# A change to a kernel

A Trainium2 kernel in Tile. Each change is traced through the code before it is run; then its result is given, and at the end why.

## The inputs

From the reference program:

~~~python
D_MODEL = 1024
BATCH = 1
SEQ = 512
DEPTH = 1
DEC_BATCH = 8
DEC_SEQ = 8
PAST_LEN = 1024
PAGE_SIZE = 128
N_DA_HEADS = 4
DA_DK = 64
DA_DV = 128
DA_WIDTH = N_DA_HEADS * DA_DV
QK_WIDTH = N_DA_HEADS * 2 * DA_DK
N_SG_GROUPS = 4
SG_CH = (D_MODEL - DA_WIDTH) // N_SG_GROUPS
SG_WIDTH = N_SG_GROUPS * SG_CH
CHUNK = 128
IN_WIDTH = 2 * QK_WIDTH + DA_WIDTH + 2 * SG_WIDTH
MIX_WIDTH = DA_WIDTH + SG_WIDTH
N_BUCKETS = 32
MAX_DISTANCE = 128
Q_BLOCK = 128
N_EXPERT_GROUPS = 4
EXPERTS_PER_GROUP = 4
N_EXPERTS = N_EXPERT_GROUPS * EXPERTS_PER_GROUP
TOP_K_IN_GROUP = 2
D_EXPERT = 512
N_MOD = 6
EPS = 1e-6
kernel_name = "hymba_diffattn_gmlp_hmoe_step"
_first_inputs = setup_inputs
_narrow_inputs = setup_inputs
~~~

The reference program's inputs, by name, type and shape:

~~~text
x_prompt: float32 [1, 512, 1024]
x_sample: float32 [8, 8, 1024]
c_prompt: float32 [1, 1024]
c_sample: float32 [8, 1024]
cache_k: float32 [80, 1, 128, 4, 128]
cache_v: float32 [80, 1, 128, 4, 128]
page_table: int32 [8, 8]
w_ada: float32 [1, 1024, 6144]
b_ada: float32 [1, 6144]
w_in: float32 [1, 1024, 2560]
w_o: float32 [1, 1024, 1024]
lam_q1: float32 [1, 64]
lam_k1: float32 [1, 64]
lam_q2: float32 [1, 64]
lam_k2: float32 [1, 64]
g_subln: float32 [1, 128]
rel_bias: float32 [32, 4]
g_sg_ln: float32 [1, 4, 128]
b_sg_ln: float32 [1, 4, 128]
w_s: float32 [1, 4, 128, 128]
b_s: float32 [1, 4, 128]
w_rg: float32 [1, 1024, 4]
b_rg: float32 [1, 4]
w_re: float32 [1, 1024, 16]
b_re: float32 [1, 16]
w_gate: float32 [1, 16, 1024, 512]
w_up: float32 [1, 16, 1024, 512]
w_down: float32 [1, 16, 512, 1024]
g_final: float32 [1024]
~~~

## The kernel

This version passes the check below. Parts that the changes do not touch are left out, as marked.

~~~python
import math
from contextlib import ExitStack
import numpy as np
import concourse.bass as bass
import concourse.tile as tile
from concourse import mybir
from concourse._compat import with_exitstack
F32 = mybir.dt.float32
F32R = mybir.dt.float32r
I32 = mybir.dt.int32
AF = mybir.ActivationFunctionType
ALU = mybir.AluOpType
AX = mybir.AxisListType
PSUM = bass.MemoryType.PSUM
DRAM = bass.MemoryType.DRAM
D = 1024
NTOK = 576
EPS = 1e-6
LAM_INIT = 0.8 - 0.6 * math.exp(-0.3 * 0)
NEG = -1e30
WLEN = 1160
W0P = 776
NBIG = 4
NSMALL = 9
NSTAT = 2 * NBIG + NSMALL
NOVER = 24
NJOB = NSTAT + NOVER
AHEAD = 10
HURRY = 4
MAX_EXACT = 16
def _bucket(n):
    n = np.maximum(n, 0)
    nf = np.maximum(n, 1).astype(np.float32)
    large = MAX_EXACT + (np.log(nf / np.float32(MAX_EXACT)) / np.float32(np.log(128 / MAX_EXACT))
                         * np.float32(32 - MAX_EXACT)).astype(np.int32)
    large = np.minimum(large, 31)
    return np.where(n < MAX_EXACT, n, large)
class _Cols:
    def __init__(self):
        self.parts = []
        self.at = {}
# ... lines 42 to 46 left out
        self.at[name] = (self.n, self.n + a.shape[1], a.shape[0])
        self.parts.append(full)
        self.n += a.shape[1]
def _constants():
# ... lines 51 to 74 left out
    c.add("iota_j", np.tile(np.arange(NOVER), (128, 1)))
    row = 128 * np.arange(5)[None] + i[:, None]
    c.add("pair", np.concatenate([row + 1, row + NTOK + 1], 1))
# ... lines 78 to 105 left out
def step_kernel(ctx, tc, a, dbg=None):
    nc = tc.nc
    (x_prompt, x_sample, c_prompt, c_sample, cache_k, cache_v, page_table, w_ada, b_ada, w_in, w_o,
     lam_q1, lam_k1, lam_q2, lam_k2, g_subln, rel_bias, g_sg_ln, b_sg_ln, w_s, b_s, w_rg, b_rg,
     w_re, b_re, w_gate, w_up, w_down, g_final, consts, start,
     y_prompt, y_sample, nk_prompt, nv_prompt, nk_sample, nv_sample, nsgv_sample) = a
    V, A, G, S = nc.vector, nc.scalar, nc.gpsimd, nc.sync
    keep = tc.keep_in_program_order
    def pool(name, bufs=1, stack=ctx, **kw):
        return stack.enter_context(tc.tile_pool(name=name, bufs=bufs, **kw))
    front, early, decode, first = (ctx.enter_context(ExitStack()) for _ in range(4))
# ... lines 117 to 119 left out
    def ring(p, n, tag):
        return lambda name, dt=F32: p.tile([128, n], dt, tag=tag, name=name)
    page = ring(pool("rc", 5), 1024, "c")
    half = ring(pool("rt", 6), 512, "t")
    small_tiles = pool("rs", 4)
    mid = pool("mid")
    pslot = ring(pool("rp", 7, front, side="right"), 2048, "p")
# ... lines 127 to 133 stand in the diff
    def open_banks(**n):
        banks.close()
        kinds.clear()
        for kind, bufs in n.items():
            kinds[kind] = pool("p" + kind, bufs, banks, space=PSUM, reuse_waits="tile")
# ... lines 139 to 142 left out
    def rows_of(row, n, parts=128):
        return bass.AP(tensor=row.tensor, offset=row.offset, ap=[[0, parts], [1, n]])
    blob = con.tile([128, _CONST.shape[1]], F32, name="blob")
    startt = vslot("startt")
    def C(name):
        table, at = (startt, _AT_START) if name in _AT_START else (blob, _AT)
        lo, hi, rows = at[name]
        return table[:rows, lo:hi]
    clock, loaded, done, pinned = 0.0, 0.0, {}, False
    def on_pe(op, out, a, *rest, **kw):
# ... lines 153 to 157 left out
        if pinned:
            keep(ins)
# ... lines 160 to 166 left out
    def in_turn(*streams):
        nonlocal clock
        live = [[g, 0.0] for g in streams]
        while live:
            ready = [done.get(s[1], math.inf) if not isinstance(s[1], float) else s[1] for s in live]
            n = next((n for n, t in enumerate(ready) if t <= clock), None)
            if n is None:
                clock = min(ready)
                assert clock < math.inf, [s[1] for s in live]
                continue
            try:
                wait = next(live[n][0])
                live[n][1] = clock + wait if isinstance(wait, (int, float)) else wait
            except StopIteration:
                del live[n]
    crow = page("crow")[:9]
    A.dma_start(crow[0:1], c_prompt)
    A.dma_start(crow[1:9], c_sample)
    S.dma_start(blob, consts)
    xin = []
    for t in range(4):
        xin.append(wpage("x"))
# ... lines 189 to 195 stand in the diff
                    bass.AP(tensor=row.tensor, offset=row.offset, ap=[[0, 32], [256, 4], [1, 128]]))
    ident, ones = C("ident"), C("ones")
    mhalf = con.tile([128, 8], F32, name="mhalf")
    G.memset(mhalf, -0.5)
    def rsqrt(src, parts, n, scale):
        t = tiny([128, 8], "rsq")
        V.tensor_scalar(t[:parts, :n], src, scale, EPS, op0=ALU.mult, op1=ALU.add)
        r = tiny([128, 8], "rsr")
        G.tensor_tensor(r[:parts, :n], t[:parts, :n], mhalf[:parts, :n], op=ALU.pow)
# ... lines 205 to 207 left out
        return V.tensor_tensor(l, raw, h, op=ALU.subtract)
# ... lines 209 to 213 left out
    ce = tiny([128, 72], "ce", bufs=1)
    A.activation(ce, pc[:, :72], AF.Exp, scale=-1.0)
    V.tensor_scalar(ce, ce, 1.0, None, op0=ALU.add)
    V.reciprocal(ce, ce)
    V.tensor_tensor(cT[:, :, 0:9], pc[:, :72].rearrange("p (k r) -> p k r", k=8),
                    ce.rearrange("p (k r) -> p k r", k=8), op=ALU.mult)
    def ada_rows(pm, n, tile_of):
        for k in range(8):
            for g in range(4):
                T.matmul(pm[32 * g:32 * g + 32, :n], cT[:, k, :], tile_of(k)[:, g * n:(g + 1) * n],
# ... lines 224 to 240 stand in the diff
        if j < 3:
            pt = bank("w")
            for c in range(2):
                T.transpose(pt[:, c * 128:(c + 1) * 128], ms[:, c * 128:(c + 1) * 128], ident)
            V.tensor_copy(modT[:, j].rearrange("p (g c) -> p g c", c=2),
                          pt[:, :256].rearrange("p (c g r) -> p g c r", c=2, g=4)[:, :, :, 0])
    MOD = {"g1": 0, "sh2": 1, "sc2": 2, "g2": 3}
    def load_mod(m, nm, sample):
        row = modd[MOD[nm], 0:1, :]
        S.dma_start(m, bass.AP(tensor=row.tensor, offset=row.offset + 1024, ap=[[1024, 8], [0, 8], [1, 1024]])
                    if sample else rows_of(row, 1024))
        return m
    xT = [vslot("xT"), vslot("xT")]
    for t in range(4):
        sq = page("sq")
        ss = tiny([128, 1], "ss")
        A.activation(sq, xin[t], AF.Square, accum_out=ss)
        V.tensor_scalar(xin[t], xin[t], rsqrt(ss, 128, 1, 1.0 / D), None, op0=ALU.mult)
        for k2 in range(2):
            pb = bank("w")
            for k in range(4):
                T.transpose(pb[:, k * 128:(k + 1) * 128], xin[t][:, (4 * k2 + k) * 128:(4 * k2 + k + 1) * 128], ident)
# ... lines 263 to 266 left out
    ss = tiny([128, 1], "ss")
    A.activation(sq[:64], xs, AF.Square, accum_out=ss[:64])
    V.tensor_scalar(xs, xs, rsqrt(ss[:64], 64, 1, 1.0 / D), None, op0=ALU.mult)
    pxs = bank("w")
    for k in range(8):
        T.transpose(pxs[:, k * 64:(k + 1) * 64], xs[:, k * 128:(k + 1) * 128], ident[:64, :64])
    h1s = half("h1s").rearrange("p (k b q) -> p k b q", k=8, b=8)
    V.tensor_copy(h1s, pxs.rearrange("p (k b q) -> p k b q", k=8, b=8))
    shT = ph.tile([128, 8, 9], F32, name="shT")
    scT = ph.tile([128, 8, 9], F32, name="scT")
# ... lines 277 to 290 stand in the diff
        T.transpose(pt[:, :128], ms, ident)
        pv = pt[:, :128].rearrange("p (j k r) -> p j k r", j=2, k=2)
        ks = slice(2 * q, 2 * q + 2)
        V.tensor_copy(shT[:, ks, :], pv[:, 0, :, 0:9])
        V.tensor_scalar(scT[:, ks, :], pv[:, 1, :, 0:9], 1.0, None, op0=ALU.add)
        yield
    def modulate(q):
        if q % 2 == 0:
            hh.append(pslot("h1h", F32R))
            hl.append(pslot("h1l", F32R))
# ... lines 301 to 306 left out
        G.tensor_tensor(h, h, scT[:, ks, 1:9, None].to_broadcast(sh4), op=ALU.mult)
        G.tensor_tensor(h, h, shT[:, ks, 1:9, None].to_broadcast(sh4), op=ALU.add)
        hv = h.rearrange("p k b q -> p k (b q)")
        A.copy(hs[:, ks, :64], hv)
        G.tensor_tensor(hs[:, ks, 64:], hv, hs[:, ks, :64], op=ALU.subtract)
    def mm3(out, x, w, first, last):
        T.matmul(out, x[0], w[0], start=first, stop=False)
        T.matmul(out, x[0], w[1], start=False, stop=False)
        T.matmul(out, x[1], w[0], start=False, stop=last)
    def mm2(out, x, w, first, last):
        T.matmul(out, x, w[0], start=first, stop=False)
# ... lines 318 to 320 left out
    vsm = [x.tile([p, 512], F32, name="vsm") for x, p in ((pd, 128), (ph, 64))]
    G.memset(vsm[0][64:, :], 0.0)
    mgs = mid.tile([64, 1024], F32, name="mgs")
    modT = mid.tile([128, 3, 8], F32, name="modT")
    def load_win(c, k2):
        raw = wpage("win")
# ... lines 327 to 329 left out
    def z_steps(c, done, sample, load, ahead=None):
        acc = [bank("acc") for _ in range(4)]
        sb = bank("x")
        ws = {}
        def prepare(k2):
            if k2 < 4:
                raw = load(c, k2)
                wh, wl = wpage("winh", F32R), wpage("winl", F32R)
                split(raw, wh, wl)
                ws[k2] = [[x[:, k * 512:(k + 1) * 512] for x in (wh, wl)] for k in range(2)]
        prepare(0)
        for k2 in range(4):
# ... lines 342 to 345 left out
            w = ws[k2]
            for k in (2 * k2, 2 * k2 + 1):
                for t in range(4):
                    cs = slice((k % 4) * 512 + t * 128, (k % 4) * 512 + (t + 1) * 128)
                    mm3(acc[t], (hh[k // 4][:, cs], hl[k // 4][:, cs]), w[k % 2], k == 0, k == 7)
                    if ahead is not None:
                        yield 0.0
# ... lines 353 to 359 stand in the diff
            done(t, acc[t], A.copy if t % 2 else V.tensor_copy)
    def load_head(c, h):
        raw, lo = wpage("win"), c * 512 + h * 128
        S.dma_start(raw.rearrange("p (k f) -> p k f", k=8), w_in[0, :, lo:lo + 128].rearrange("(k p) f -> p k f", p=128))
        return raw
    def z_heads(raw, h, scale, zTs):
        wh, wl = wpage("winh", F32R), wpage("winl", F32R)
        split(raw, wh, wl)
        pz, pzs = bank("acc"), bank("acc")
        for k in range(8):
            cs = slice((k % 4) * 512, (k % 4 + 1) * 512)
            wk = [x[:, k * 128:(k + 1) * 128] for x in (wh, wl)]
            T.matmul(pz, wk[0], hh[k // 4][:, cs], start=(k == 0), stop=False)
            T.matmul(pz, wk[0], hl[k // 4][:, cs], start=False, stop=False)
            T.matmul(pzs[:, :128], wk[0], hs[:, k], start=(k == 0), stop=False)
            T.matmul(pz, wk[1], hh[k // 4][:, cs], start=False, stop=(k == 7))
            T.matmul(pzs[:, :128], wk[1], hs[:, k], start=False, stop=(k == 7))
        z = half("zT")
# ... lines 378 to 381 left out
    def key_rows(h, kT):
# ... lines 383 to 385 left out
        kn = half("kn")
# ... lines 387 to 389 left out
    def attention_tables():
        lq = half("lq")[:, :256].rearrange("p (j d) -> p j d", j=4)
        for j, src in enumerate((lam_q1, lam_k1, lam_q2, lam_k2)):
            S.dma_start(lq[:, j, :], rows_of(src, 64))
        V.tensor_tensor(lq[:, 0:2, :], lq[:, 0:4:2, :], lq[:, 1:4:2, :], op=ALU.mult)
        ls = tiny([128, 2], "ls", bufs=1)
# ... lines 396 to 398 left out
        V.tensor_scalar(lam, lam, LAM_INIT, None, op0=ALU.add)
        V.tensor_scalar(nlam, lam, -1.0, None, op0=ALU.mult)
        V.scalar_tensor_tensor(cfac, C("map1n"), lam, C("map0"), op0=ALU.mult, op1=ALU.add)
        relb = tiny([33, 4], "relb", bufs=1)
# ... lines 403 to 405 left out
        for j in range(3):
# ... lines 407 to 409 left out
            bv = half("bv")
# ... lines 411 to 414 left out
        S.dma_start(hank, bass.AP(tensor=bwt.tensor, offset=bwt.offset + W0P, ap=[[1, 128], [WLEN, 4], [1, 256]]))
        hd = page("hd")[:32]
        hdn = tiny([32, 8], "hdn", bufs=1)
        for h in range(4):
            S.dma_start(hd[8 * h:8 * h + 8], bass.AP(tensor=bwt.tensor, offset=bwt.offset + h * WLEN,
                                                     ap=[[1, 8], [1, 1024]]))
            S.dma_start(hdn[8 * h:8 * h + 8], bass.AP(tensor=bwt.tensor, offset=bwt.offset + h * WLEN + 1024,
                                                      ap=[[1, 8], [1, 8]]))
        S.dma_start(far, rows_of(rel_bias[31:32, :], 4))
        S.dma_start(gsub, rows_of(g_subln, 128))
# ... lines 425 to 444 left out
    cfac = pd.tile([128, 1], F32, name="cfac")
    biasP = ph.tile([128, 4, 256], F32, name="biasP")
    far = ph.tile([128, 4], F32, name="far")
    biasD = pd.tile([128, 1024], F32, name="biasD")
    snew = pd.tile([128, 8, 64], F32, name="snew")
    junk = mid.tile([128, 128], F32, name="junk")
    gsub = mid.tile([128, 128], F32, name="gsub")
    kvi = pd.tile([128, 8, 4], I32, name="kvi")
    def page_rows():
        pti = tiny([128, 8], "pti", I32, bufs=1)
        for i in range(8):
            pg_ = page_table[:, i:i + 1]
            S.dma_start(pti[16 * i:16 * i + 16], bass.AP(tensor=pg_.tensor, offset=pg_.offset, ap=[[0, 16], [8, 8]]))
        ptf = tiny([128, 8], "ptf", bufs=1)
        V.tensor_copy(ptf, pti)
        keep(V.scalar_tensor_tensor(kvi, ptf[:, :, None].to_broadcast([128, 8, 4]), 64.0,
                                    C("pid16")[:, None, :].to_broadcast([128, 8, 4]), op0=ALU.mult, op1=ALU.add))
    def gather(t, view, idx):
        G.indirect_dma_start(out=t, out_offset=None, in_=view,
                             in_offset=bass.IndirectOffsetOnAxis(ap=idx, axis=0))
        return t
    ck = cache_k.rearrange("n l (r h j) a d -> (n l r h) (j a d)", r=16, h=4)
    cv = cache_v.rearrange("n l (r h j) a d -> (n l r h) (j a d)", r=16, h=4)
    oacc = mgs[:, :512]
    qbd = pd.tile([128, 8, 4, 32], F32, name="qbd")
    mxn = pd.tile([128, 8], F32, name="mxn")
    def decode_start():
        V.memset(qbd, 0.0)
        for m in range(2):
            V.tensor_copy(qbd[64 * m:64 * m + 64, :, :, 8 * m:8 * m + 8].rearrange("p b h q -> p h b q"),
                          qTs[64 * m:64 * m + 64].rearrange("p h (b q) -> p h b q", b=8))
        pn = bank("w")
        for b in range(8):
            for h in range(4):
                T.matmul(pn[32 * h:32 * h + 32, b * 64:(b + 1) * 64], qbd[:, b, h, :], kTs[:, h, :],
                         start=True, stop=True)
        V.tensor_tensor(snew, pn.rearrange("p (b k) -> p b k", b=8), snew, op=ALU.add)
        V.reduce_max(mxn, snew, axis=AX.X)
# ... lines 483 to 485 left out
        kn = half("kn")[:64]
# ... lines 487 to 489 left out
    def decode_all():
        kr, vr = ([[None] * 4 for _ in range(8)] for _ in range(2))
        def fetch(t, slot, view, b, ns):
            if b < 8:
                for n in ns:
                    t[b][n] = gather(slot("kvraw"), view, kvi[:, b, n:n + 1])
                    done["kv", b, n, view is cv] = arrival(1.46)
        def scores(b, hf, P):
            yield ("kv", b, 2 * hf + 1, False)
            sp = bank("s")
            for pair in range(2):
                kts = []
                for h in (2 * pair, 2 * pair + 1):
# ... lines 503 to 506 left out
                    kts.append(half("ktr"))
                    (V.tensor_copy if h % 2 else A.copy)(kts[-1], pk)
                yield 1.1
                for h in (2 * pair, 2 * pair + 1):
                    T.matmul(sp[32 * h:32 * h + 32, :], qbd[:, b, h, :], kts[h % 2], start=True, stop=True)
                yield 0.0
            V.tensor_tensor(P[:, hf * 512:(hf + 1) * 512], sp, biasD[:, hf * 512:(hf + 1) * 512], op=ALU.add)
            fetch(kr, kslot, ck, b + 1, (2 * hf, 2 * hf + 1))
            if hf == 0:
                fetch(vr, vslot, cv, b + 1, (0, 1))
        def softmax(b, P):
            Pn = tiny([128, 64], "Pn", bufs=2)
            mx = tiny([128, 1], "mxd")
            V.reduce_max(mx, P, axis=AX.X)
            V.tensor_scalar(mx, mx, mxn[:, b:b + 1], -1.0, op0=ALU.max, op1=ALU.mult)
            sm = tiny([128, 2], "smd")
            A.activation(P, P, AF.Exp, bias=mx, accum_out=sm[:, 0:1])
            A.activation(Pn, snew[:, b, :], AF.Exp, bias=mx, accum_out=sm[:, 1:2])
            st = tiny([128, 1], "std")
            V.tensor_tensor(st, sm[:, 0:1], sm[:, 1:2], op=ALU.add)
            V.reciprocal(st, st)
            cb = tiny([128, 32], "cbd", bufs=2)
# ... lines 529 to 531 left out
        def values(b, P, Pn, cb):
# ... lines 533 to 537 left out
            aT = half("aTd")
            A.copy(aT[:, :256], pa[:, :256])
            V.tensor_copy(aT[:64, 256:288], pa[:64, 256:288])
            G.memset(aT[64:128, 256:288], 0.0)
# ... lines 542 to 551 left out
            om = half("omd")
            V.tensor_tensor(om.rearrange("p (h d) -> p h d", h=4), po.rearrange("p (h d) -> p h d", h=4),
                            C("hmask")[:, :, None].to_broadcast([128, 4, 128]), op=ALU.mult)
            fetch(vr, vslot, cv, b + 1, (2, 3))
            yield 1.2
            pq = bank("s")
            q = slice(32 * (b // 4), 32 * (b // 4) + 32)
            T.matmul(pq[q, :], C("selo")[:, 24 - 8 * (b % 4):56 - 8 * (b % 4)], om, start=True, stop=True)
            if b % 4 == 0:
                V.tensor_copy(oacc[q, :], pq[q, :])
# ... lines 562 to 567 stand in the diff
            P = page("Pd")
            yield from scores(b, 0, P)
            if before:
                yield from values(b - 1, *before)
            yield from scores(b, 1, P)
            before = softmax(b, P)
        for k in range(8):
            load_wo(k, kslot if k < 4 else vslot)
        yield from values(7, *before)
        done["decoded"] = clock + 1.0
    def subln(o, p):
        b3 = [p, 4, 128]
        o3 = o.rearrange("p (h d) -> p h d", h=4)
        va = tiny([128, 4], "va")
# ... lines 582 to 586 left out
    def prompt_scores(h, i, qT, kT):
# ... lines 588 to 594 left out
        for m in range(2):
            V.tensor_tensor(P[:, m, n - near:n], outs[m][:, n - near:n], biasP[:, h, 256 - near:], op=ALU.add)
            if n > near:
                A.activation(P[:, m, :n - near], outs[m][:, :n - near], AF.Identity, bias=far[:, h:h + 1])
        mx = tiny([128, 2], "mxp")
        V.reduce_max(mx, P[:, :, :n], axis=AX.X)
        V.tensor_scalar(mx, mx, -1.0, None, op0=ALU.mult)
        sm = tiny([128, 2], "smp")
        for m in range(2):
            A.activation(P[:, m, :n], P[:, m, :n], AF.Exp, bias=mx[:, m:m + 1], accum_out=sm[:, m:m + 1])
# ... lines 605 to 609 left out
    def prompt_values(h, i, P, zv, o):
# ... lines 611 to 614 left out
        aT = half("aTp")
        (A.copy if i % 2 else V.tensor_copy)(aT[:, :n], pa[:, :n])
        po = bank("w")
        for j in range(i + 1):
            T.matmul(po[:, :128], aT[:, j * 128:(j + 1) * 128],
                     zv[:, j, h * 128:(h + 1) * 128], start=(j == 0), stop=(j == i))
# ... lines 621 to 627 left out
    def lnorm(z, p):
        z3 = z.rearrange("p (g c) -> p g c", g=4)
        mu = tiny([128, 4], "mu")
        V.reduce_sum(mu[:p], z3, axis=AX.X)
        V.tensor_scalar(mu[:p], mu[:p], -1.0 / 128, None, op0=ALU.mult)
        va = tiny([128, 4], "vg")
        for g in range(4):
            A.activation(junk[:p], z3[:, g, :], AF.Square, bias=mu[:p, g:g + 1],
# ... lines 636 to 641 left out
    def gate_tables():
        S.dma_start(gln, rows_of(g_sg_ln, 512))
        S.dma_start(bln, rows_of(b_sg_ln, 512))
        ws = half("ws").rearrange("p (g i) -> p g i", g=4)
        S.dma_start(ws, w_s[0].rearrange("g i j -> i g j"))
        pw = bank("w")
        for g in range(4):
            T.transpose(pw[:, g * 128:(g + 1) * 128], ws[:, g, :], ident)
        V.tensor_tensor(wsT, pw.rearrange("p (g i) -> p g i", g=4),
                        C("upto")[:, None, :].to_broadcast([128, 4, 128]), op=ALU.mult)
        bs = half("bs")[:4, :128]
# ... lines 653 to 656 left out
        sgin = tiny([8, 36], "sgin", bufs=1)
# ... lines 658 to 692 left out
    def router_tables():
        wge = half("wge")
# ... lines 695 to 699 left out
        S.dma_start(br[:, 0:4], rows_of(b_rg, 4))
        S.dma_start(br[:, 4:20], rows_of(b_re, 16))
# ... lines 702 to 706 left out
    def mix_transposed(mg, m):
        for x in m:
            x.append(pslot("m", F32R))
        for k in range(4):
            pm = bank("acc")
            for t in range(4):
                T.transpose(pm[:, t * 128:(t + 1) * 128], mg[:, t, k * 128:(k + 1) * 128], ident)
            split(pm, *(x[-1][:, k * 512:(k + 1) * 512] for x in m))
            yield 0.0
    def out_weights(j):
        raw, wh, wl = wpage("wo"), wpage("woh", F32R), wpage("wol", F32R)
        S.dma_start(raw.rearrange("p (k f) -> p k f", k=8), w_o[0, :, j * 128:(j + 1) * 128].rearrange("(k p) f -> p k f", p=128))
        keep(split(raw, wh, wl))
        return wh, wl
    def out_cols(j, w, m, xs_, zT):
        px, pz = bank("acc"), bank("acc")
        for t in range(4):
            T.transpose(px[:, t * 128:(t + 1) * 128], xs_[t][:, j * 128:(j + 1) * 128], ident)
# ... lines 725 to 731 left out
        z = zT[j // 4][:, (j % 4) * 512:(j % 4 + 1) * 512]
        A.activation(z, pz, AF.Copy, scale=modT[:, 0, j:j + 1])
        V.tensor_tensor(z, z, px, op=ALU.add)
    def router_prompt():
        pl = bank("w")
        sh = tiny([128, 8, 20], "shl", bufs=1)
# ... lines 738 to 742 left out
    def second_prompt(k2, xs_, zT, ss, sc2):
        cs = slice(k2 * 512, (k2 + 1) * 512)
        sq = half("sq2")
        pms = []
        def keep_rows(pm, o):
            x1 = half("x1")
            A.copy(x1, pm)
            S.dma_start(x1d[rows_at(o)[0], cs], x1)
        for o in range(4):
            pm = bank("acc")
            for k in range(4):
                T.transpose(pm[:, k * 128:(k + 1) * 128], zT[k2][:, k * 512 + o * 128:k * 512 + (o + 1) * 128], ident)
            keep(V.tensor_tensor(xs_[o][:, cs], pm, sc2[:, cs], op=ALU.mult))
            A.activation(sq, pm, AF.Square, accum_out=ss[:, o, k2:k2 + 1])
            pms.append(pm)
            if not k2:
                keep_rows(pms.pop(), o)
            yield 0.0
        pl = bank("s")
        for k in range(4):
            T.matmul(pl[32 * k:32 * k + 32, :], wk[:, 4 * k2 + k, :], zT[k2][:, k * 512:(k + 1) * 512],
                     start=True, stop=True)
        if k2:
            V.tensor_tensor(lgT[0], pl, lgT[0], op=ALU.add)
        else:
            lgT.append(half("lgT"))
            V.tensor_copy(lgT[0], pl)
        for o, pm in enumerate(pms):
            keep_rows(pm, o)
    def logits_prompt(ss):
        sr = tiny([128, 4], "ssr", bufs=1)
        V.tensor_tensor(sr, ss[:, :, 0], ss[:, :, 1], op=ALU.add)
        r = rsqrt(sr, 128, 4, 1.0 / D)
        pl = bank("x")
        for o in range(4):
            T.matmul(pl[:, 20 * o:20 * o + 20], lgT[0][:, o * 128:(o + 1) * 128], C("selg"), start=True, stop=True)
# ... lines 779 to 783 left out
    def norm_prompt(o, x, r, sh2):
        hp = wpage("h2p")
        A.mul(x, x, r[:, o:o + 1])
        G.tensor_tensor(hp.rearrange("t (k d) -> t d k", k=8), x.rearrange("t (d k) -> t d k", k=8),
                        sh2.rearrange("t (d k) -> t d k", k=8), op=ALU.add)
        S.dma_start(h2d[rows_at(o)[0], :], hp)
    def second_sample(wo, x, g1, sc2, sh2):
        mT = half("msT")
        load_x(4, x)
        pm = bank("w")
        for k in range(8):
            T.transpose(pm[:, k * 64:(k + 1) * 64], mgs[:, k * 128:(k + 1) * 128], ident[:64, :64])
        A.copy(mT, pm)
# ... lines 797 to 804 left out
        hi = half("zhi")
        A.copy(hi[:64], pz[64:128, :])
        for cc, z in enumerate((pz[:64], hi[:64])):
            cs = slice(cc * 512, (cc + 1) * 512)
            tm = half("gm")
            keep(V.tensor_tensor(tm[:64], z, g1[:, cs], op=ALU.mult))
            V.tensor_tensor(x[:64, cs], x[:64, cs], tm[:64], op=ALU.add)
# ... lines 812 to 814 left out
        s2 = tiny([128, 1], "ss2")
        A.activation(h2[:p], x[:p], AF.Square, accum_out=s2[:p])
        r = rsqrt(s2[:p], p, 1, 1.0 / D)
        V.scalar_tensor_tensor(h2[:p], x[:p], r, sc2[:p], op0=ALU.mult, op1=ALU.mult)
# ... lines 819 to 823 left out
        for k2 in range(2):
            pm = bank("w")
            for k in range(4):
                kk = k2 * 4 + k
                T.transpose(pm[:, k * p:(k + 1) * p], hp[:p, kk * 128:(kk + 1) * 128], ident[:p, :p])
            A.copy(hT[:, k2 * 4:k2 * 4 + 4, :p], pm[:, :4 * p].rearrange("p (k t) -> p k t", k=4))
# ... lines 830 to 841 left out
    def route(P, t0, n):
        ts_ = slice(t0, t0 + n)
        lg = L[:P, ts_].rearrange("p t (r e) -> p t r e", e=4)
        def tl(shape, name):
            return tiny([128, 5] + shape, name, bufs=1)[:P, ts_]
# ... lines 847 to 869 left out
        V.reduce_sum(gp, d, axis=AX.X)
# ... lines 871 to 873 left out
        V.tensor_tensor(d2, d2, og, op=ALU.mult)
        V.reduce_sum(e2, d2, axis=AX.X)
        A.activation(e2, e2, AF.Exp)
        rr = tl([], "rr")
        V.tensor_scalar(rr, e2, 1.0, None, op0=ALU.add)
# ... lines 879 to 887 left out
    idxo = con.tile([128, NOVER, 2], I32, name="idxo")
    toti = con.tile([128, 1], I32, name="toti")
    NCOL = (NSTAT, NOVER)
    idxt, idxd = ([con.tile([128, n], I32, name=f"{x}{i}") for i, n in enumerate(NCOL)] for x in ("idxt", "idxd"))
    fixed = con.tile([128, NSTAT], F32, name="fixed")
    FAR = 128.0 * NJOB
    def positions():
# ... lines 895 to 898 left out
        pos = tiny([128, 6, 16], "pos", bufs=2)
        V.tensor_copy(pos, pp[:, :96].rearrange("p (t e) -> p t e", e=16))
        return pos
    def pair_rows(slot, ncol, ring):
        se = tiny([128, 2, 5, 16], "se", bufs=1)
        V.tensor_tensor(se, E, slot[:, None].to_broadcast([128, 2, 5, 16]), op=ALU.mult)
        slots, sjf, srf = (tiny([128, 2, 5], x, bufs=1) for x in ("slots", "sjf", "srf"))
        V.reduce_sum(slots, se, axis=AX.X)
        sj = tiny([128, 2, 5], "sj", I32, bufs=1)
        V.tensor_copy(sj, slots)
        V.tensor_scalar(sj, sj, 7, None, op0=ALU.logical_shift_right)
        V.tensor_copy(sjf, sj)
        V.scalar_tensor_tensor(srf, sjf, -128.0, slots, op0=ALU.mult, op1=ALU.add)
        pp = bank("x")
        for t, k in ((0, 4), (4, 1)):
            orow = ring("orow").rearrange("p (j t r) -> p j t r", j=2, t=4)[:, :, :k]
            sh = [128, 2, k, 128]
            V.tensor_tensor(orow, C("iota_r")[:, None, None, :].to_broadcast(sh),
                            srf[:, :, t:t + k, None].to_broadcast(sh), op=ALU.is_equal)
            ojob = tiny([128, 2, 4, NOVER], "ojob", bufs=1)[:, :, :k, :ncol]
            sh = [128, 2, k, ncol]
            V.tensor_tensor(ojob, C("iota_j")[:, None, None, :ncol].to_broadcast(sh),
                            sjf[:, :, t:t + k, None].to_broadcast(sh), op=ALU.is_equal)
            V.tensor_tensor(ojob, ojob, C("pair").rearrange("p (j t) -> p j t", j=2)[:, :, t:t + k, None]
                            .to_broadcast(sh), op=ALU.mult)
            for m in range(k):
                p = 64 if t == 4 else 128
                for j in range(2):
                    T.matmul(pp[:, :ncol], orow[:p, j, m], ojob[:p, j, m],
                             start=(t + m + j == 0), stop=(t + j == 5))
        return pp[:, :ncol]
    def write_lists(pair, i):
        n = NCOL[i]
        pd1, pd2 = (tiny([128, 24], x, bufs=1)[:, :n] for x in ("pd1", "pd2"))
        V.tensor_scalar(pd1, pair, float(NTOK), -float(NTOK), op0=ALU.is_gt, op1=ALU.mult)
        V.scalar_tensor_tensor(pd1, pair, -1.0, pd1, op0=ALU.add, op1=ALU.add)
        V.tensor_scalar(idxt[i], pd1, 0.0, None, op0=ALU.max)
        V.tensor_scalar(pd2, pair, 0.0, C("trash"), op0=ALU.is_equal, op1=ALU.mult)
        V.scalar_tensor_tensor(idxd[i], pair, -1.0, pd2, op0=ALU.add, op1=ALU.add)
    def order_experts():
        two = tiny([128, 2, 16], "two", bufs=1)
# ... lines 940 to 950 left out
        V.reduce_sum(rank, work16, axis=AX.X)
# ... lines 952 to 955 left out
        V.reduce_sum(eid, work16, axis=AX.X)
# ... lines 957 to 959 left out
        V.tensor_scalar(big, rank, float(NBIG), None, op0=ALU.is_lt)
        V.tensor_scalar(base, rank, float(NBIG), None, op0=ALU.min)
        V.tensor_tensor(base, base, rank, op=ALU.add)
        V.tensor_scalar(base, base, 128.0, None, op0=ALU.mult)
        V.tensor_scalar(cap, rank, float(NBIG + NSMALL), 64.0, op0=ALU.is_lt, op1=ALU.mult)
        V.scalar_tensor_tensor(cap, big, 192.0, cap, op0=ALU.mult, op1=ALU.add)
        yield 7.5
        slot = tiny([128, 5, 16], "slot", bufs=1)
        s5 = [128, 5, 16]
        V.tensor_tensor(slot, pos[:, :5], cap[:, None, :].to_broadcast(s5), op=ALU.is_ge)
        V.scalar_tensor_tensor(slot, slot, FAR, pos[:, :5], op0=ALU.mult, op1=ALU.add)
        V.tensor_tensor(slot, slot, base[:, None, :].to_broadcast(s5), op=ALU.add)
        V.tensor_copy(fixed, pair_rows(slot, NSTAT, modt))
        write_lists(fixed, 0)
    def list_over():
        pos = positions()
        over = st([128, 16], "over")
        V.tensor_tensor(over, pos[:, 5, :], cap, op=ALU.subtract)
        nj, nj1 = st([128, 16], "nj"), st([128, 16], "nj1")
        V.tensor_scalar(nj, over, 0.0, None, op0=ALU.is_gt)
        for k in range(1, 5):
# ... lines 981 to 987 left out
        V.reduce_sum(ob, work16, axis=AX.X)
        tot = st([128, 1], "tot")
        V.reduce_sum(tot, nj, axis=AX.X)
        V.tensor_copy(toti, tot)
        yield
        slot = tiny([128, 5, 16], "slot", bufs=1)
        s5 = [128, 5, 16]
        V.tensor_tensor(slot, pos[:, :5], cap[:, None, :].to_broadcast(s5), op=ALU.is_lt)
        V.scalar_tensor_tensor(slot, slot, FAR, pos[:, :5], op0=ALU.mult, op1=ALU.add)
        shift = st([128, 16], "shift")
        V.scalar_tensor_tensor(shift, ob, 128.0, cap, op0=ALU.mult, op1=ALU.subtract)
        V.tensor_tensor(slot, slot, shift[:, None, :].to_broadcast(s5), op=ALU.add)
        write_lists(pair_rows(slot, NOVER, page), 1)
        yield
        oe = st([128, 16], "oe")
        V.tensor_tensor(oe, ob, nj, op=ALU.add)
        s24 = [128, NOVER, 16]
        ge, le2 = (half(x)[:, :NOVER * 16].rearrange("p (a b) -> p a b", a=NOVER) for x in ("ge", "le2"))
        ij = C("iota_j")[:, :NOVER, None].to_broadcast(s24)
# ... lines 1007 to 1009 left out
        V.tensor_tensor(ge, ge, le2, op=ALU.mult)
        V.tensor_tensor(ge, ge, C("iota_e")[:, None, :].to_broadcast(s24), op=ALU.mult)
        oeid = st([128, NOVER], "oeid")
        V.reduce_sum(oeid, ge, axis=AX.X)
        V.scalar_tensor_tensor(idxo, oeid[:, :, None].to_broadcast([128, NOVER, 2]), 256.0,
                               C("pid2")[:, None, :].to_broadcast([128, NOVER, 2]), op0=ALU.mult, op1=ALU.add)
    yd = dram.tile([2 * NTOK + 128, 1024], F32, name="yd")
# ... lines 1017 to 1020 left out
    raws = {}
    def load_half(r, n):
        slot = {"p": pslot, "v": vslot}[raw_order[len(raws) % 12]]
        raws[r, n] = gather(slot("wraw"), (wgv, wuv, wdv)[n // 2], idxw[:, r, n % 2:n % 2 + 1])
    def load_tokens(j, p):
        xg = page("xg")
        G.indirect_dma_start(out=xg[:p], out_offset=None, in_=h2d[:, :],
                             in_offset=bass.IndirectOffsetOnAxis(ap=idxt[0][:p, j:j + 1], axis=0))
        return xg
    def put(y, j, p):
        G.indirect_dma_start(out=yd[:, :], out_offset=bass.IndirectOffsetOnAxis(ap=idxd[0][:p, j:j + 1], axis=0),
                             in_=y[:p], in_offset=None)
    def halves(raw):
        out = []
        for q in range(2):
            h, l = wpage("weh", F32R), wpage("wel", F32R)
            split(raw[:, q * 1024:(q + 1) * 1024], h, l)
            out.append((h, l))
        return out
    def big_job(r, js):
        n = len(js)
# ... lines 1042 to 1055 left out
        for j in range(2):
            for hf in range(2):
                yield
                w = halves(raws[r, 2 * j + hf])
                if hf == 0:
                    pz[j] = [bank("acc") for _ in range(n)]
# ... lines 1062 to 1067 left out
        for b in range(n):
            sg, he = half("sg"), half("he")
# ... lines 1070 to 1078 left out
        for hf in range(2):
            yield
            w = halves(raws[r, 4 + hf])
            if hf == 0:
                py = [[bank("acc"), bank("acc")] for _ in range(n)]
# ... lines 1084 to 1089 left out
        ys = [page("y") for _ in range(n)]
# ... lines 1091 to 1097 left out
    def small_job(r, j):
# ... lines 1099 to 1103 left out
        xT = half("xT")
# ... lines 1105 to 1114 left out
        sg, he = half("sg"), half("he")
# ... lines 1116 to 1121 left out
        eT = half("eT")
        V.tensor_copy(eT[:, :256], phh[:, :256])
        yield
        py = bank("acc")
# ... lines 1126 to 1138 left out
    for q in range(4):
        next(first_steps[q])
        if q < 2:
            wins.append(load_win(2, q))
    first_z = z_steps(2, lambda t, pz, ev: ev(zv[:, t, :], pz), vsm[0][:64], lambda c, k2: wins[k2])
    for q in range(4):
        next(first_steps[q])
        modulate(q)
        if q > 0:
            next(first_z)
# ... lines 1149 to 1159 stand in the diff
    mgA = pslot("mgA").rearrange("p (t f) -> p t f", t=4)
    held = None
    for h in range(4):
        qT = z_heads(next_heads[0], h, 0.125, qTs)
        kT = z_heads(next_heads[1], h, 1.0, kTs)
        if h < 3:
            next_heads = [load_head(c, h + 1) for c in range(2)]
        if h == 0:
            next(tables)
            next(tables)
        if h == 1:
            gate_tables()
        if held:
            for i in range(4):
                prompt_values(h - 1, i, held[i], zv, mgA)
# ... lines 1175 to 1185 stand in the diff
        prompt_values(3, i, held[i], zv, mgA)
    def bulk():
        nonlocal late, modt, mods
        zvs = pslot("zvs").rearrange("p (t f) -> p t f", t=4)
        zu = pslot("zu").rearrange("p (t f) -> p t f", t=4)
        yield from z_steps(4, lambda t, pz, ev: ev(zvs[:, t, :], pz), vsm[1], load_win, True)
        norms = [lambda t=t: lnorm(zvs[:, t, :], 128) for t in range(4)] + [lambda: lnorm(vsm[1], 64)]
        norms += [lambda t=t: subln(mgA[:, t, :], 128) for t in range(4)]
        for n, wait in enumerate(z_steps(3, lambda t, pz, ev: ev(zu[:, t, :], pz), mgs[:, 512:], load_win, True)):
            if n % 3 == 2 and norms:
                norms.pop(0)()
            yield wait
        S.dma_start(nsgv_sample.rearrange("b l q g c -> (b l q) (g c)"), vsm[1])
        m = [[], []]
        yield from mix_transposed(mgA, m)
        yield from gating(zvs, zu)
        early.close()
        late = ctx.enter_context(ExitStack())
        modt = ring(pool("mx", 5, late, side="right", reuse_waits="tile"), 1024, "m")
        mods = [load_mod(modt(nm), nm, False) for nm in ("sc2", "sh2")]
        x1 = pslot("x1")
        xr.extend(load_x(o, x) for o, x in enumerate((x1[:, :1024], x1[:, 1024:], modt("x1"), modt("x1"))))
        ws = [out_weights(0)]
        yield from mix_transposed(zu, m)
        zT.extend([pslot("zT"), pslot("zT")])
        for j in range(8):
            if j < 7:
                ws.append(out_weights(j + 1))
            yield from out_cols(j, ws[j], m, xr, zT)
            if j == 6:
                yield from second_prompt(0, xr, zT, ss, mods[0])
        done["projected"] = clock
        done["last"] = clock + 1.4
    def load_wo(k, slot):
        wo.append(slot("wo"))
        S.dma_start(wo[k], w_o[0, k * 128:(k + 1) * 128, :])
        done["wo", k] = arrival(1.46)
    def prompt_chain():
        yield "last"
        yield from second_prompt(1, xr, zT, ss, mods[0])
        r = logits_prompt(ss)
        route(128, 0, 4)
        for o in range(4):
            norm_prompt(o, xr[o], r, mods[1])
        yield 8.0
        yield "sampled"
        lists = order_experts()
        wait = next(lists)
        for rn in plan[:HURRY]:
            load_half(*rn)
        yield wait
        for _ in lists:
            pass
    def sample_chain():
        nonlocal vslot, act0
        yield "decoded"
        g1, sc2, sh2 = (load_mod(t(nm)[:64], nm, True) for nm, t in (("g1", page), ("sc2", page), ("sh2", modt)))
        subln(oacc, 64)
        yield from second_sample(wo, page("x1s"), g1, sc2, sh2)
        decode.close()
        vslot = ring(pool("rv", 5, rv), 2048, "v")
        act0 = ring(pool("ra0", 3, decode, reuse_waits="tile"), 1024, "a")
        route(64, 4, 1)
        done["sampled"] = clock
# ... lines 1250 to 1252 left out
    plan, used, keys, at = [], [], {}, 0
# ... lines 1254 to 1259 left out
            plan += [(q, n) for n in ns]
            used += [at] * len(ns)
            at += 1
    late = modt = mods = act0 = None
    zT, xr, wo, lgT = [], [], [], []
# ... lines 1265 to 1271 stand in the diff
                S.dma_start(dbg[nm], t_)
    events = []
    def add(key, fn):
        events.append((key, len(events), fn))
    def add_job(gen, keys):
        step = lambda: next(gen)
# ... lines 1278 to 1285 left out
    for n in range(5):
        add(at / 2 + 2 * n, lambda: next(more, None))
    for i, rn in enumerate(plan[HURRY:]):
        add(used[max(i + HURRY - AHEAD, 0)] - 0.3, lambda rn=rn: load_half(*rn))
# ... lines 1290 to 1296 left out
    act1 = ring(pool("ra", 5, late, side="right", reuse_waits="tile"), 1024, "a")
    until(at - 3)
    ends = [vslot("end") for _ in range(4)]
    ends = [e[:, c:c + 1024] for e in ends for c in (0, 1024)]
    gf, g2p, g2s, x1 = ends[0], ends[1], ends[2], ends[3:]
    S.dma_start(gf, rows_of(g_final, 1024))
# ... lines 1303 to 1309 left out
    decode.close()
    front.close()
    open_banks(acc=2, w=2, ms=2)
    lp = ctx.enter_context(tc.tile_pool(name="loop", bufs=1, reuse_waits="tile"))
    fin = ring(pool("fin", 10, reuse_waits="tile"), 1024, "y")
    nover = nc.values_load(toti[0:1, 0:1], min_val=0, max_val=NOVER)
    with tc.For_i(0, nover, 1) as i:
        io = lp.tile([128, 4], I32, name="io")
        V.tensor_copy(io[:, 0:2], idxo[:, bass.ds(i, 1), :].rearrange("p a h -> p (a h)"))
        V.tensor_copy(io[:, 2:3], idxt[1][:, bass.ds(i, 1)])
        V.tensor_copy(io[:, 3:4], idxd[1][:, bass.ds(i, 1)])
        xg = lp.tile([128, 1024], F32, name="lxg")
        G.indirect_dma_start(out=xg, out_offset=None, in_=h2d[:, :],
                             in_offset=bass.IndirectOffsetOnAxis(ap=io[:, 2:3], axis=0))
# ... lines 1324 to 1330 left out
        def stream(view, hf):
            return gather(lp.tile([128, 2048], F32, name="lraw", bufs=2), view, io[:, hf:hf + 1])
# ... lines 1333 to 1350 left out
        py = [bank("ms"), bank("ms")]
# ... lines 1352 to 1361 left out
        G.indirect_dma_start(out=yd[:, :], out_offset=bass.IndirectOffsetOnAxis(ap=io[:, 3:4], axis=0),
                             in_=lxT, in_offset=None)
    def finish(o):
        rows, p = rows_at(o)
        y0, y1, x = fin("y0")[:p], fin("y1")[:p], x1[o][:p]
        for j, y in enumerate((y0, y1)):
            S.dma_start(y, yd[j * NTOK + rows.start:j * NTOK + rows.stop, :])
        yield
        A.mul(y0, y0, wts[:p, o, 0:1])
        keep(V.scalar_tensor_tensor(y0, y1, wts[:p, o, 1:2], y0, op0=ALU.mult, op1=ALU.add))
        yield
        keep(G.tensor_tensor(y0, y0, (g2s if o == 4 else g2p)[:p], op=ALU.mult))
        yield
        keep(V.tensor_tensor(x, x, y0, op=ALU.add))
        s3 = tiny([128, 1], "s3", bufs=5)
# ... lines 1377 to 1380 left out
        keep(V.scalar_tensor_tensor(y0, x, r, gf[:p], op0=ALU.mult, op1=ALU.mult))
        S.dma_start(y_sample.rearrange("b q d -> (b q) d") if o == 4 else y_prompt[0, o * 128:(o + 1) * 128], y0)
        yield
    tiles = [finish(o) for o in range(5)]
    for g in tiles:
        next(g)
    for n in range(10):
        for i, g in enumerate(tiles):
            if 0 <= n - i < 5:
                next(g)
_INS = ['x_prompt', 'x_sample', 'c_prompt', 'c_sample', 'cache_k', 'cache_v', 'page_table', 'w_ada', 'b_ada',
# ... lines 1392 to 1396 left out
def kernel(**inputs):
    import concourse.bacc as _bacc
    from concourse.bass_utils import run_bass_kernel_spmd as _run
# ... lines 1400 to 1413 left out
~~~

## The check

Each version is built for the chip and then run in the instruction-level simulator with its race detector on. The run must end, and the outputs must be finite and agree with the reference within bounds. A version can fail by a data race, a semaphore race, a deadlock, NaN or inf, wrong values, a read of memory that it has not written, or a refusal by the build. The simulator fills memory that was never written with NaN and refuses most reads of bytes that still belong to an earlier tile. Tile gives a tile its slot at its first write; tiles of one tag take their slots in the order in which the code first writes them, while other ready work may be reordered; a deadlock over slots is found when the kernel is built.

## Change 1, to the kernel above

~~~diff
--- before.py
+++ after.py
@@ -127,7 +127,8 @@
     wpage = ring(pool("rw", 6, front, side="right"), 1024, "w")
     ph = pool("ph", 1, early, side="right")
     pd = pool("pd", 1, decode)
-    vslot = ring(pool("rv", 5, first), 2048, "v")
+    kslot = ring(pool("rk", 4, decode), 1024, "k")
+    vslot = ring(pool("rv", 3, first), 2048, "v")
     def tiny(shape, name, dt=F32, bufs=4):
         return small_tiles.tile(shape, dt, name=name, bufs=bufs)
     kinds = {}
@@ -189,7 +190,7 @@
         S.dma_start(xin[t], x_prompt[0, t * 128:(t + 1) * 128])
     xs = page("xs")[:64]
     S.dma_start(xs, x_sample.rearrange("b q d -> (b q) d"))
-    bias0 = vslot("bias0")[:, :512].rearrange("p (q f) -> p q f", q=4)
+    bias0 = half("bias0").rearrange("p (q f) -> p q f", q=4)
     for g in range(4):
         row = b_ada[0:1, g // 2 * 1024 + g % 2 * 128:]
         A.dma_start(bias0[32 * g:32 * g + 32],
@@ -224,17 +225,16 @@
                          start=(k == 0), stop=(k == 7))
     modd = dram.tile([4, 9, 1024], F32, name="modd")
     def ada_rest(j):
-        ws = [vslot("wada") for _ in range(4)]
+        ws = [vslot("wada")[:, c:c + 1024] for _ in range(2) for c in (0, 1024)] + [kslot("wada") for _ in range(4)]
         for k in range(8):
-            S.dma_start(ws[k // 2][:, (k % 2) * 1024:(k % 2 + 1) * 1024],
-                        w_ada[0, k * 128:(k + 1) * 128, (j + 2) * 1024:(j + 3) * 1024])
+            S.dma_start(ws[k], w_ada[0, k * 128:(k + 1) * 128, (j + 2) * 1024:(j + 3) * 1024])
         ms = half("modsb")[:, :256]
         bias = half("modb")[:, :256]
         for g in range(4):
             S.dma_start(bias[32 * g:32 * g + 32],
                         rows_of(b_ada[0:1, (j + 2) * 1024 + g * 256:(j + 2) * 1024 + (g + 1) * 256], 256, 32))
         pm = bank("acc")
-        ada_rows(pm, 256, lambda k: ws[k // 2][:, (k % 2) * 1024:(k % 2 + 1) * 1024])
+        ada_rows(pm, 256, lambda k: ws[k])
         V.scalar_tensor_tensor(ms, pm[:, :256], 1.0 if j == 2 else 0.0, bias, op0=ALU.add, op1=ALU.add)
         for g in range(4):
             S.dma_start(modd[j][:, g * 256:(g + 1) * 256], ms[32 * g:32 * g + 9])
@@ -277,14 +277,17 @@
     hs = ph.tile([128, 8, 128], F32R, name="hs")
     hh, hl = [], []
     def ada_first(q):
-        ws = [pslot("wada"), (pslot if q < 3 else vslot)("wada")]
+        ws = [pslot("wada")]
+        ws += [pslot("wada")] if q < 3 else [kslot("wada"), kslot("wada")]
+        tile_of = lambda k: (ws[k // 4][:, (k % 4) * 512:(k % 4 + 1) * 512] if q < 3 or k < 4 else
+                             ws[k // 2 - 1][:, (k % 2) * 512:(k % 2 + 1) * 512])
         src = w_ada[0].rearrange("(k p) (j f) -> p k j f", p=128, j=6)
         for k in range(8):
-            S.dma_start(ws[k // 4][:, (k % 4) * 512:(k % 4 + 1) * 512].rearrange("p (j f) -> p j f", j=2),
+            S.dma_start(tile_of(k).rearrange("p (j f) -> p j f", j=2),
                         src[:, k, 0:2, q * 256:(q + 1) * 256])
         yield
         pm = bank("w")
-        ada_rows(pm, 128, lambda k: ws[k // 4][:, (k % 4) * 512:(k % 4 + 1) * 512])
+        ada_rows(pm, 128, tile_of)
         ms = bias0[:, q]
         V.tensor_tensor(ms, pm[:, :128], ms, op=ALU.add)
         pt = bank("w")
@@ -353,7 +356,7 @@
             for k in (2 * k2, 2 * k2 + 1):
                 mm2(sb, hs[:, k, :], w[k % 2], k == 0, k == 7)
             yield 0.0
-        lo = wpage("zlo")[:, :512]
+        lo = half("zlo")
         A.copy(lo[:64], sb[64:128, :])
         V.tensor_tensor(sample, sb[:64, :], lo[:64], op=ALU.add)
         for t in range(4):
@@ -562,6 +565,7 @@
             else:
                 V.tensor_tensor(oacc[q, :], pq[q, :], oacc[q, :], op=ALU.add)
         fetch(kr, kslot, ck, 0, range(4))
+        yield 0.0
         fetch(vr, vslot, cv, 0, range(4))
         before = None
         for b in range(8):
@@ -1149,11 +1153,12 @@
             if q < 3:
                 wins.append(load_win(2, q + 1))
     zv = pslot("zv").rearrange("p (t f) -> p t f", t=4)
+    next(first_z)
+    next_heads = [load_head(c, 0) for c in range(2)]
     for _ in first_z:
         pass
     S.dma_start(startt[:, :_START.shape[1]], start)
-    S.dma_start(nv_prompt[0, 0].rearrange("(t p) h d -> p t (h d)", p=128), zv)
-    next_heads = [load_head(c, 0) for c in range(2)]
+    G.dma_start(nv_prompt[0, 0].rearrange("(t p) h d -> p t (h d)", p=128), zv)
     tables = attention_tables()
     next(tables)
     router_tables()
@@ -1175,11 +1180,12 @@
         held = [prompt_scores(h, i, qT, kT) for i in range(4)]
         key_rows(h, kT)
         ada_rest(h)
-        if h == 3:
+        if h == 2:
             page_rows()
+            decoding = decode_all()
+            next(decoding)
     router_prompt()
     first.close()
-    kslot = ring(pool("rk", 4, decode), 1024, "k")
     vslot = ring(pool("rv", 6, decode), 1024, "v")
     decode_start()
     for i in range(4):
@@ -1265,7 +1271,7 @@
     ss = tiny([128, 4, 2], "ss2p", bufs=1)
     rv = ctx.enter_context(ExitStack())
     open_banks(acc=4, w=2, s=1, x=1)
-    in_turn(sample_chain(), prompt_chain(), decode_all(), bulk())
+    in_turn(sample_chain(), prompt_chain(), decoding, bulk())
     if dbg is not None:
         for nm, t_ in (("L", L), ("idxt", idxt[1]), ("idxo", idxo), ("toti", toti)):
             if nm in dbg:
~~~

### Trace

1. The diff, in order.
- Pools: `kslot` (tag "k", 4 slots of 1024 F32, 4 KiB each) now opens early in `decode`. `vslot` in `first` drops from 5 slots of 8 KiB to 3.
- `bias0` moves from a `vslot` tile to a `half` tile (tag "t").
- `ada_rest`: weights go in two `vslot` tiles, cut into four 1024 views, plus four `kslot` tiles.
- `ada_first`: q=3 uses one `pslot` and two `kslot` tiles through `tile_of`.
- `z_steps`: `lo` moves from `wpage` to `half`.
- `decode_all`: a `yield 0.0` between the K fetch and the V fetch.
- Setup: one `next(first_z)`, then the head loads earlier; the `nv_prompt` store moves from S to G.
- Head loop: `page_rows()` moves from h==3 to h==2, and `decode_all()` is created and advanced once there. The late `kslot` ring is removed.
- `in_turn` receives `decoding`.

2. Space on the left side while `first` is open. Before: 5*8 = 40 KiB. After: 4*4 + 3*8 = 40 KiB. After `first.close()` the layout is 16 KiB of rk plus 6*4 KiB of rv, as in the old code. The stack order is pd, rk, rv, so closing `first` removes the top ring. No growth.

3. `bias0` shape: a half tile has 512 columns, and `"p (q f) -> p q f"` with q=4 gives f=128. Each group g writes rows 32g..32g+31 as [32, 4, 128], matching the source pattern `[[0, 32], [256, 4], [1, 128]]`. `ms = bias0[:, q]` is [128, 128]. Readers see the same bytes as before.
It occupies one of 6 "t" slots until `ada_first(3)`. `h1s` is a second long-lived one. Four stay for short tiles in that phase.

4. `ada_first` indices. For q=0..2, k=5 gives `ws[1][:, 512:1024]`, as before. For q=3, k=0..3 gives `ws[0]` at columns 0, 512, 1024 and 1536. k=4 and 5 give `ws[1]` at 0 and 512, and k=6 and 7 give `ws[2]` at 0 and 512. `ada_rows` with n=128 reads g*128 up to 512. Every byte read is written by the matching DMA.

5. `ada_rest` indices: `ws` has 4 views and 4 tiles, so 8 entries for k=0..7, each 1024 wide. `ada_rows` with n=256 reads up to column 1024.
Do three `vslot` slots suffice? The two `xT` tiles are the norm stage's tiles. `startt` is first written after `first_z`, and the two "wada" tiles make three with it. The count closes.

6. `lo = half("zlo")` is [128, 512]; `A.copy(lo[:64], sb[64:128, :])` writes what the next add reads. The shape fits, and only rows written are read.

7. The early `next(first_z)`: the q loop advances it at q=1, 2, 3, so three of the four k2 steps have run. The added call runs k2=3 and stops at the `yield 0.0`. The remaining tail takes `half`, not `wpage`, so two head loads in "w" do not stand in front of anything it needs. Later the two `z_heads` calls of a head each add winh and winl: 2 + 4 of 6 slots. This closes.

8. `G.dma_start` of `zv`: the source is SBUF F32 and the destination DRAM, with no cast stated. A plain copy from the GpSimd queue is legal by the Trainium skill's DMA page. Tile orders it after the `done` writes of `zv`.

9. `page_rows()` at h==2 writes `kvi`, from `page_table` and `C("pid16")`, before `next(decoding)`. The first advance of `decode_all` runs `fetch(kr, kslot, ck, 0, range(4))` and stops at the new yield. It gathers `kr[0][0]` to `kr[0][3]`, four "kvraw" tiles from `kslot`. The index tile is written before the read. `fetch(vr, vslot, cv, 0, ...)` runs after resumption, when `vslot` has been rebound to the 1024 ring, as intended.

10. Who needs "k" slots, in code order?
- `ada_first(3)`: 2 tiles, read by its `ada_rows`.
- h=0: `ada_rest(0)`, 4 tiles, read by its matmuls.
- h=1: 4 tiles, likewise.
- h=2: `ada_rest(2)`, 4 tiles; then `next(decoding)`, 4 kvraw tiles. These take the four slots once `ada_rows` of j=2 has finished.
- h=3: `ada_rest(3)`, `[kslot("wada") for _ in range(4)]`, 4 more tiles, first written by `S.dma_start(ws[k], ...)` for k=4..7.
Question: are the kvraw tiles released by then?

11. The readers of `kr[0]` are in `scores(0, hf, P)`, reached only through `in_turn(..., decoding, ...)`, after the head loop, `router_prompt()`, `decode_start()` and a fresh `open_banks`. Nothing between the gather and that point reads them. A slot is released only after all its accessors, and all four slots are held. So `ws[4]` of j=3 waits for the transposes of `kr[0]`.

12. Could the scheduler simply run `scores(0)` first? Its transposes go to a `pk` bank that is evacuated by `kts.append(half("ktr"))` and a copy, in tag "t". `ada_rest(3)` has earlier "t" tiles: `ms = half("modsb")`, first written by `V.scalar_tensor_tensor(ms, pm[:, :256], ...)`. Tiles of one tag are first written in code order, so `ktr` cannot be written before `ms` of j=3. That `ms` needs `pm`, which needs all eight weight tiles, including `ws[4]`.
The transposes for both halves need successive `pk` banks, at most 2 in "w", each held until its `ktr` copy. Heads 0 to 3 over two halves exceed that, so releasing all four kvraw tiles needs `ktr` writes.

13. The cycle: `ws[4..7]` (j=3) wait for kvraw release; kvraw release waits for the scores transposes; those wait for `ktr` copies; `ktr` waits for `ms` (j=3); `ms` waits for the matmuls on `ws[4..7]`. Could `ada_rest(3)` be skipped? The diff prints `ada_rest(h)` unguarded in `for h in range(4)`, and its body has no exit. In the old code the K ring was opened and filled only after the loop, so no "wada" tile stood behind a gather.

14. Weighing: layouts, indices, space and the other moved tiles close. The K prefetch at h==2 fills the only four "k" slots one iteration before the last user of the ring as weight space. This does not depend on timing, and a deadlock over slots is found when the kernel is built. The forecast is a deadlock, before any value is computed.

Verdict before the run: it deadlocks (chance of passing: 4 in 100).

### Result

The version deadlocked.

~~~text
DeadlockException: Deadlock detected!
Tile wada_1866 (needed by I-1874, InstDMACopy from kernel.py::230) is waiting for a slot of tag 'k' of pool 'rk' (bufs=4); all of that tag's slots are held by kvraw_1626, kvraw_1630, kvraw_1634, kvraw_1638.
Tile winl_2222 (needed by I-2224, InstTensorTensor from kernel.py::209) is waiting for a slot of tag 'w' of pool 'rw' (bufs=6); all of that tag's slots are held by win_2219, winh_2076, winh_2082, winh_2221, winl_2077, winl_2083.
Tile kvraw_2264 (needed by I-2267, InstDMACopy from kernel.py::466) is waiting for a slot of tag 'v' of pool 'rv' (bufs=6); all of that tag's slots are held by kvraw_2035, kvraw_2039, kvraw_2043, kvraw_2047, kvraw_2125, kvraw_2129.
If the tiles on a line above must be live at the same time, raise bufs= for their tag or give some of them another tag.
  line 1416, in kernel: with tile.TileContext(nc) as tc:
~~~

## Trying a fix

Steps 10 to 13 hold: `wada_1866` is a weight tile of `ada_rest(3)`, and `kvraw_1626` to `kvraw_1638` are the four gathers of `next(decoding)` at `h == 2`. Tag "k" needs that prefetch after its last weight use, so only the advance moves behind `ada_rest(3)`.

~~~diff
--- before.py
+++ after.py
@@ -1183,4 +1183,5 @@
         if h == 2:
             page_rows()
+        if h == 3:
             decoding = decode_all()
             next(decoding)
~~~

Tag "k" now takes all weight tiles first, and the four K gathers wait only for the j=3 matmuls, which need no gather. `kvi` is still written at `h == 2`, before its reader, and the gathers still precede `router_prompt()`. No space total changes. The waits on "winl" and the V gather look like consequences of the stalled decode. The left risk is a fault in the "t" or "v" counts hidden behind this one. Chance of passing: 86 in 100.

The patched version passed the check.

The run confirms that the fault is gone and shows no second one; the patched version was not run on a chip. The patch cures the fault. It gives up starting the K gathers during head 3. "Tag "k" now takes all weight tiles first" is false: `load_wo(k, kslot if k < 4 else vslot)` takes four more later. For the same reason "its last weight use" holds only for the "wada" tiles. The comprehension over `vslot("wada")` could still be mended to call it twice.

## Why change 1 failed

The deciding rule is from the statement of the check: tiles of one tag are first written in code order, and a slot goes to a tile at its first write. Before the change, `first.close()` and the opening of the K ring stood between the last `ada_rest` and the first K gather, so no "wada" tile could stand behind a gather. The link through tag "t" in step 12 is likely, but the message does not name it.

On a chip. The build stops while the instructions are being ordered, so no program exists and nothing reaches a chip.

The trace in hindsight. The forecast was right; steps 10 and 11 decided it. Steps 1 and 5 are false: "two `vslot` tiles" and "the two "wada" tiles make three with it". The comprehension `vslot("wada")[:, c:c + 1024] for _ in range(2) for c in (0, 1024)` calls `vslot` four times, so `ada_rest` takes four tiles there and uses half of each. Step 14 is false where it calls `ada_rest(3)` "the last user of the ring as weight space": `load_wo` puts four `w_o` tiles there later. The three-slot ring still passes in the patched version, likely because the matmuls of each k release their tile in turn. In step 12, that each `pk` takes a "w" bank rests on left-out lines.

To carry over. When a prefetch is moved ahead into a ring that other code still uses, list every later first write under that tag up to the prefetched tiles' readers, and check that those readers need no such write that can only get its slot from a prefetched tile. Count slot calls in the element expression of a comprehension, the part before its first `for`, once per pass of the whole comprehension.
